# A change to a kernel

A Trainium2 kernel in Tile. Each change is traced through the code before it is run; then its result is given, and at the end why.

## The inputs

From the reference program:

~~~python
D_MODEL = 1024
BATCH = 1
SEQ = 512
DEPTH = 2
PLE_DIM = 256
HEAD_DIM = 64
SB_WIDTH = D_MODEL // 4
SB_HEADS = SB_WIDTH // HEAD_DIM
MLA_WIDTH = D_MODEL // 2
MLA_HEADS = MLA_WIDTH // HEAD_DIM
MLA_NOPE_DIM = 64
MLA_ROPE_DIM = 32
MLA_V_DIM = HEAD_DIM
MLA_Q_RANK = 384
MLA_KV_RANK = 256
CONV_WIDTH = D_MODEL // 4
CONV_K = 3
MIX_WIDTH = SB_WIDTH + MLA_WIDTH + CONV_WIDTH
IN_SIZES = (SB_WIDTH, SB_WIDTH, SB_WIDTH,
            MLA_Q_RANK, MLA_KV_RANK, MLA_ROPE_DIM,
            CONV_WIDTH, CONV_WIDTH, CONV_WIDTH)
IN_WIDTH = sum(IN_SIZES)
D_FF = 2816
Q_BLOCK = 128
ROPE_BASE = 10000.0
EPS = 1e-6
NEG_INF = -1e30
kernel_name = "hybrid_sb_mla_shortconv_macaron"
_drawn_inputs = setup_inputs
def setup_inputs(seed: int = 0) -> dict:
    key = jax.random.key(seed)
    ks = iter(jax.random.split(key, 32))
    def dense(shape, fan_in):
        return jax.random.normal(next(ks), shape, jnp.float32) * fan_in ** -0.5
    def gain(dim):
        return 1.0 + 0.05 * jax.random.normal(next(ks), (DEPTH, dim), jnp.float32)
    x = jax.random.normal(next(ks), (BATCH, SEQ, D_MODEL), jnp.float32)
    p = jax.random.normal(next(ks), (DEPTH, BATCH, SEQ, PLE_DIM), jnp.float32)
    offsets = jax.random.randint(next(ks), (BATCH, 1), 0, 1024, dtype=jnp.int32)
    positions = offsets + jnp.arange(SEQ, dtype=jnp.int32)[None, :]
    return {
        "x": x, "p": p, "positions": positions,
        "g_ffn1_pre": gain(D_MODEL),
        "w1_gate": dense((DEPTH, D_MODEL, D_FF), D_MODEL),
        "w1_up": dense((DEPTH, D_MODEL, D_FF), D_MODEL),
        "w1_down": dense((DEPTH, D_FF, D_MODEL), D_FF),
        "g_ffn1_post": gain(D_MODEL),
        "g_mix_pre": gain(D_MODEL),
        "w_in": dense((DEPTH, D_MODEL, IN_WIDTH), D_MODEL),
        "g_mla_q": gain(MLA_Q_RANK),
        "w_mla_uq": dense((DEPTH, MLA_Q_RANK, MLA_HEADS * (MLA_NOPE_DIM + MLA_ROPE_DIM)), MLA_Q_RANK),
        "g_mla_kv": gain(MLA_KV_RANK),
        "w_mla_ukv": dense((DEPTH, MLA_KV_RANK, MLA_HEADS * (MLA_NOPE_DIM + MLA_V_DIM)), MLA_KV_RANK),
        "w_conv": dense((DEPTH, CONV_K, CONV_WIDTH), CONV_K),
        "w_out": dense((DEPTH, MIX_WIDTH, D_MODEL), MIX_WIDTH),
        "g_mix_post": gain(D_MODEL),
        "g_ffn2_pre": gain(D_MODEL),
        "w2_gate": dense((DEPTH, D_MODEL, D_FF), D_MODEL),
        "w2_up": dense((DEPTH, D_MODEL, D_FF), D_MODEL),
        "w2_down": dense((DEPTH, D_FF, D_MODEL), D_FF),
        "g_ffn2_post": gain(D_MODEL),
        "g_ple_pre": gain(D_MODEL),
        "w_ple_gate": dense((DEPTH, D_MODEL, D_MODEL), D_MODEL),
        "w_ple_proj": dense((DEPTH, PLE_DIM, D_MODEL), PLE_DIM),
        "g_ple_post": gain(D_MODEL),
    }
def setup_inputs(seed=0):
    import zlib
    import numpy as np
    out = dict(_drawn_inputs(seed))
    spreads = {}
    factors = {'g_mla_q': 7.994, 'g_mla_kv': 5.278, 'g_ffn2_post': 2.95, 'g_ple_pre': 3.971}
    for name, (base, spread) in spreads.items():
        noise = np.random.default_rng([zlib.crc32(name.encode()), seed]).standard_normal(out[name].shape)
        drawn = base * np.exp(spread * noise) if base else spread * noise
        out[name] = __import__('jax').numpy.asarray(drawn.astype(out[name].dtype))
    for name, factor in factors.items():
        out[name] = (out[name] * factor).astype(out[name].dtype)
    return out
~~~

## The kernel

This version passes the check below. Parts that the changes do not touch are left out, as marked.

~~~python
import math
from contextlib import ExitStack, contextmanager, nullcontext
from types import SimpleNamespace
import numpy as np
import concourse.bass as bass
import concourse.tile as tile
from concourse import mybir
from concourse._compat import with_exitstack
F32 = mybir.dt.float32
F32R = mybir.dt.float32r
I32 = mybir.dt.int32
AF = mybir.ActivationFunctionType
ALU = mybir.AluOpType
PSUM = bass.MemoryType.PSUM
P = 128
S = 512
D = 1024
DEPTH = 2
NK = D // P
DFF = 2816
NF = DFF // P
TB = S // P
EPS = 1e-6
NEG = -(2.0**100)
HEADS = 8
WBUFS = {"raw": 4, "wh": 8, "wl": 8}
AT_DOWN = (3, 13)
AT_OUT = (9, 18)
AT_PLE = (8, 14)
AT_END = (8, 16)
FIRST = 3
ROW_AT = 5
MORE = 1
PROJ = 8
LAST_POOL = (2, 6)
DIRECT = 2
ON_FFN1 = 'vv gg vg'
ON_FFN2 = 'vv vv vv'
ON_MIX = 'vg vg vg'
ON_PLE = 'vv vg vg'
ON_IN = 'vv'
ON_VT = 'v'
ON_VAL = 'vv'
ON_PAIR = 'gv'
ON_WO1 = 'g'
ON_WO2 = 'v'
E_SPH = 'v'
E_SPL = 'v'
E_WH = 'a'
E_WL = 'g'
E_MH = 'v'
E_PTH = 'a'
E_CU = 'v'
E_CY = 'v'
E_CL = 'g'
E_ROT = 'g'
E_QH = 'a'
E_QL = 'g'
E_KH = 'a'
E_KL = 'g'
E_PART = 'a'
E_PROJ = 'a'
E_NORM = 'avvv'
FOLD = 'kq'
LAST_DOWN = 1
LAST_OUT = 8
LAST_PLE = 2
SLOTS = {"a": 20, "m": 16, "s": 35}
HID_TAGS = {"s": "m" * 8 + "a" * 10 + "s" * 4, "m": "a" * 10 + "s" * 12}
BANKS = {"z": 3, "s": 2, "v": 1, "d": 1, "f": 1}
DENSE = 'zfdszzs'
DENSE_MIX = 'fssd'
KEY_TILES = 4
MIX_ORDER = 'k0 s0 lk s1 s2 lq s3 c0 r0 p0 c1 v0 p1 m0 f4 m1 f5 r1 p2 m2 f7 f6 m3 p3 m4 m5 m6 f3 m7 f0 f2 f1'
DOWN_CHUNKS = ((0, 8), (8, 16), (16, 22))
HALVES = (slice(0, S // 2), slice(S // 2, S))
OUT_ORDER = (0, 1, 6, 7, 2, 3, 4, 5)
EARLY = (6, 4, 4, 6, 4, 4, 5, 5)
WO_ORDER = [int(s[1]) for s in MIX_ORDER.split() if s[0] == "f"], range(NK)
WO_COLS = [], []
for _cols, _order, _late in zip(WO_COLS, WO_ORDER, (0, 1)):
    _w = [8 - EARLY[m] if _late else EARLY[m] for m in _order]
    _cols += [None] * NK
    for _i, _m in enumerate(_order):
        _cols[_m] = sum(_w[:_i]), sum(_w[:_i + 1])
G_COLS = {}
_n = 0
for _name, _w in (
    ("ffn1_pre", 8), ("ffn1_post", 8), ("mix_pre", 8), ("mix_post", 8),
    ("ffn2_pre", 8), ("ffn2_post", 8), ("ple_pre", 8), ("ple_post", 8),
    ("mla_q", 3), ("mla_kv", 2), ("conv", 6),
):
    G_COLS[_name] = _n
    _n += _w
G_N = _n
C_ID, C_MS, C_MM, C_TRI, C_ONE, C_COL = 0, 128, 256, 384, 512, 640
C_N = 644
_TWO_PI = 2 * math.pi
def _centered(v):
    return v - _TWO_PI * round(v / _TWO_PI)
def _constants():
    c = np.zeros((P, C_N), np.float32)
    i = np.arange(P)
    c[:, C_ID:C_ID + P] = np.eye(P)
    c[:, C_MS:C_MS + P] = np.where(i[:, None] >= i[None, :], NEG, 0.0)
    c[:, C_MM:C_MM + P] = np.where(i[None, :] > i[:, None], NEG, 0.0)
    c[:, C_TRI:C_TRI + P] = np.where(i[:, None] >= i[None, :], -1.0, 0.0)
    c[:, C_ONE:C_ONE + P] = -1.0
    c[:, C_COL] = (10000.0 ** (-(i % 16) / 16.0)).astype(np.float32)
    c[:, C_COL + 1] = np.where(i % 32 < 16, -1.0, 1.0)
    c[:, C_COL + 2] = math.pi / 2
    c[:, C_COL + 3] = 1.0
    return c
@with_exitstack
def hybrid_trunk(ctx: ExitStack, tc: tile.TileContext, a: dict, out: bass.AP):
    nc = tc.nc
    V, A, T, G = nc.vector, nc.scalar, nc.tensor, nc.gpsimd
    cst = ctx.enter_context(tc.tile_pool(name="cst", bufs=1))
    wp = ctx.enter_context(tc.tile_pool(name="wp", bufs=1))
    sp = ctx.enter_context(tc.tile_pool(name="sp", bufs=1))
    tp = ctx.enter_context(tc.tile_pool(name="tp", bufs=3))
    ps = ctx.enter_context(tc.tile_pool(name="ps", bufs=1, space=PSUM))
    def slot(dt=F32, name="s", tag="s"):
        return sp.tile([P, S], dt, tag=tag, name=name, bufs=SLOTS[tag])
    def aslot(dt=F32, name="a"):
        return slot(dt, name, "a")
    turn, dense = [0], [DENSE]
    def bank(name="ps", tag=None):
        if tag is None:
            tag = dense[0][turn[0] % len(dense[0])]
            turn[0] += 1
        return ps.tile([P, S], F32, tag=tag, name=name, bufs=BANKS[tag])
    def copy(e, out, in_):
        if e == "a":
            A.copy(out=out, in_=in_)
        else:
            {"v": V, "g": G}[e].tensor_copy(out=out, in_=in_)
    def tt(e, out, in0, in1, op):
        {"v": V, "g": G}[e].tensor_tensor(out=out, in0=in0, in1=in1, op=op)
    def f(ap):
        return ap.bitcast(F32)
    def split(src, tag="s"):
        h, lo = slot(F32R, "h", tag), slot(F32R, "l", tag)
        A.copy(out=h, in_=src)
        V.tensor_tensor(out=lo, in0=src, in1=f(h), op=ALU.subtract)
        return h, lo
    A.preload_act_table_set("silu_and_others")
    gains = cst.tile([P, DEPTH, G_N], F32, name="gains")
    nc.scalar.dma_start(out=gains, in_=a["small"])
    x = [cst.tile([P, S], F32, name=f"x{k}") for k in range(NK)]
    def load_x(*ks):
        for k in ks:
            nc.sync.dma_start(out=x[k], in_=a["x"][:, k, :])
    load_x(0)
    con = cst.tile([P, 4], F32, name="con")
    ones_col = con[:, 3:4]
    ident = cst.tile([P, P], F32, name="ident")
    conr = cst.tile([P, 5 * P], F32R, name="conr")
# ... lines 159 to 163 left out
    def load_constants():
        nc.scalar.dma_start(out=con, in_=a["const"][:, C_COL:C_COL + 4])
        nc.scalar.dma_start(out=ident, in_=a["const"][:, C_ID:C_ID + P])
    def round_constants():
        tri = slot(name="tri")
        nc.scalar.dma_start(out=tri, in_=a["const"][:, C_MS:C_MS + 4 * P])
        A.copy(out=conr[:, 0:P], in_=ident)
        A.copy(out=conr[:, P:5 * P], in_=tri)
    half = cst.tile([P, DEPTH, 2, 8], F32, name="half")
    for l in range(DEPTH):
        for i, n in enumerate(("ffn1_post", "ffn2_post")):
            V.tensor_scalar(out=half[:, l, i, :], in0=gains[:, l, G_COLS[n]:G_COLS[n] + 8],
                            scalar1=0.5, scalar2=None, op0=ALU.mult)
    def gain(l, name, k):
        c = G_COLS[name] + k
        return gains[:, l, c:c + 1]
    def load_w(src, slabs, cols, on="vv"):
        per = S // cols
        return [w for k0 in range(0, slabs, per)
                for w in halves(load_raw(src[:, k0:min(k0 + per, slabs)], cols), on[k0 // per % len(on)])]
    def wtile(tag, n, cols, dt):
        t = wp.tile([P, n * cols], dt, tag=tag, name=tag, padded_shape=[P, S], bufs=WBUFS[tag])
        return t.rearrange("p (a b) -> p a b", a=n)
    def load_raw(src, cols):
        raw = wtile("raw", src.shape[1], cols, F32)
        nc.sync.dma_start(out=raw, in_=src)
        return raw
    def halves(raw, on="v"):
        _, n, cols = raw.shape
        h, lo = wtile("wh", n, cols, F32R), wtile("wl", n, cols, F32R)
        A.copy(out=h, in_=raw)
        (G if on == "g" else V).tensor_tensor(out=lo, in0=raw, in1=f(h), op=ALU.subtract)
        return [(h[:, k], lo[:, k]) for k in range(n)]
    def mm3(o, wh, wl, xh, xl, start, stop):
        T.matmul(o, wh, xh, start=start, stop=False)
        T.matmul(o, wh, xl, start=False, stop=False)
        T.matmul(o, wl, xh, start=False, stop=stop)
    def product(o, w, xs, first=True, cols=slice(0, S), tick=lambda: None, last=True):
        oc = o[:, cols]
        n = len(xs)
        for k in range(n):
            (wh, wl), (xh, xl) = w[k], xs[k]
            kw = dict(skip_group_check=True)
            T.matmul(oc, wh, xh[:, cols], start=first and k == 0, stop=False, **kw)
            T.matmul(oc, wh, xl[:, cols], start=False, stop=False, **kw)
            product.last = T.matmul(oc, wl, xh[:, cols], start=False, stop=last and k == n - 1, **kw)
            tick()
    def start():
        def load(t, c):
            m, j = divmod(t, 2)
            raw[t, c] = load_raw(a["w1_gu"][0, m, j][:, 4 * c:4 * c + 4], P)
        def part(k):
            g = gain(0, "ffn1_pre", k)
            h, lo = xs[k]
            A.activation(out=h, in_=x[k], func=AF.Copy, scale=g)
            V.scalar_tensor_tensor(out=lo, in0=x[k], scalar=g, in1=f(h), op0=ALU.mult, op1=ALU.subtract)
        xs = [(slot(F32R, "xh"), slot(F32R, "xl")) for _ in range(NK)]
        raw, w = {}, {}
        for k, tc_ in enumerate(((0, 0), (1, 0), (0, 1), (1, 1))):
            load(*tc_)
            load_x(k + 1)
        load_x(*range(5, NK))
        load_constants()
        for k, t in enumerate(((0, 0), (1, 0), (0, 1), (1, 1))):
            part(k)
            w[t] = halves(raw[t])
        for k, c in ((4, 0), (6, 1)):
            load(2, c)
            part(k)
            w[2, c] = halves(raw[2, c])
            part(k + 1)
        first = [(w[t, 0] + w[t, 1], bank()) for t in range(3)]
# ... lines 236 to 244 left out
    def rsqrt_cols(o, v4, inv_d, between):
        c0, c1 = 0.703952253, 2.38924456
        a = 0.375 * c0**5
        lam = a**-2
        n = o.shape[1]
        t = lambda name, dt=F32: tp.tile([P, TB], dt, tag=name, name=name)[:, 0:n]
        v, y0, q, z, w = t("r_v"), t("r_y0", I32), t("r_q"), t("r_z"), t("r_w")
        y = f(y0)
        mul, add, sub = ALU.mult, ALU.add, ALU.subtract
        for op, kw in (
            (V.tensor_scalar, dict(out=v, in0=v4, scalar1=inv_d * lam, scalar2=EPS * lam, op0=mul, op1=add)),
# ... lines 256 to 261 left out
            (V.tensor_tensor, dict(out=q, in0=q, in1=z, op=mul)),
            (V.scalar_tensor_tensor, dict(out=w, in0=q, scalar=-1.25 / (0.375 * c0**2), in1=q, op0=add, op1=mul)),
            (V.scalar_tensor_tensor, dict(out=o, in0=w, scalar=1.875 / (0.375 * c0**4), in1=z, op0=add, op1=mul)),
        ):
            op(**kw)
            between()
    class Rstd:
        def __init__(self, dim, cols=slice(0, S), tag="v"):
            self.dim, self.blocks, self.st, self.tag = dim, blocks(cols), None, tag
        def add(self, *sqs, last=False, cols=None):
            for n, sq in enumerate(sqs):
                for b in blocks(cols) if cols else self.blocks:
                    i = self.blocks.index(b)
                    start = self.st is None
                    if start:
                        self.st = bank("st", self.tag)[:, 0:len(self.blocks)]
                    T.matmul(self.st[:, i:i + 1], sq[:, b], ones_col, start=start,
                             stop=last and n == len(sqs) - 1, skip_group_check=True)
        def col(self, between=lambda: None):
            n = len(self.blocks)
            self.rt = tp.tile([P, n], F32, tag=f"rt{n}", name="rt", bufs=4)
            rsqrt_cols(self.rt, self.st, 1.0 / self.dim, between)
            return self.rt
        def row(self, out, tag):
            n = len(self.blocks)
            rb = bank("rb", tag)[:, 0:n * P]
            for b in range(n):
                T.transpose(rb[:, b * P:(b + 1) * P], self.rt[:, b:b + 1].to_broadcast([P, P]), ident)
            A.copy(out=out, in_=rb)
    def rstd(sqs, dim, tag="v"):
        r = Rstd(dim, tag=tag)
        r.add(*sqs, last=True)
        rb = slot(name="rb")
        rt = r.col()
        r.row(rb, tag)
        return rt, rb
    def blocks(cols):
        return [slice(c, c + P) for c in range(cols.start, cols.stop, P)]
    class Squares:
        def __init__(self, cols=slice(0, S), tag="s", tiles=None):
            self.cols, self.tag, self.tiles = cols, tag, tiles
            self.acc, self.last, self.n = None, None, 0
        def tile(self):
            if self.tiles is None:
                return slot(name="sq", tag=self.tag)
            return self.tiles[0 if self.n == 0 else 1 + self.n % (len(self.tiles) - 1)]
        def add(self, src):
            c, t = self.cols, self.tile()
            self.fold()
            A.activation(out=t[:, c], in_=src, func=AF.Square)
            if self.n == 0:
                self.acc = t
            else:
                self.last = t
            self.n += 1
        def fold(self):
            if self.last is not None:
                c = self.cols
                G.tensor_tensor(out=self.acc[:, c], in0=self.acc[:, c], in1=self.last[:, c], op=ALU.add)
                self.last = None
        def parts(self):
            return [t for t in (self.acc, self.last) if t is not None]
    class Entry:
        def __init__(self, l, name, update, row_b, tag):
            self.l, self.name, self.update, self.row_b = l, name, update, row_b
            self.xs = [(slot(F32R, "xh", tag), slot(F32R, "xl", tag)) for _ in range(NK)]
            self.tiles = [slot(name="sq") for _ in range(4)]
            self.sqs = [self.half(HALVES[0])]
        def half(self, c):
            sq = Squares(c, tiles=self.tiles)
            with tc.manual_schedule(engines={V.engine}):
                self.update(0, c)
                for k in range(NK):
                    g = gain(self.l, self.name, k)
                    h, lo = (t[:, c] for t in self.xs[k])
                    ia = A.activation(out=h, in_=x[k][:, c], func=AF.Copy, scale=g)
                    if k + 1 < NK:
                        self.update(k + 1, c)
                    iv = V.scalar_tensor_tensor(out=lo, in0=x[k][:, c], scalar=g, in1=f(h), op0=ALU.mult,
                                                op1=ALU.subtract)
                    sq.add(x[k][:, c])
            sq.fold()
# ... lines 344 to 346 left out
        def products(self, tiles, more=lambda: None):
            ca, cb = HALVES
            with tc.manual_schedule(engines={T.engine}):
                for k in range(NK):
                    for w, o in tiles:
                        product(o, w[k:k + 1], self.xs[k:k + 1], k == 0, ca, last=k == NK - 1)
                    if k == ROW_AT:
                        self.row_b()
            self.sqs.append(self.half(cb))
            for w, o in tiles:
                product(o, w, self.xs, False, cb)
            more()
            r = Rstd(D)
            with tc.issue_after(product.last.ins):
                for sq, c in zip(self.sqs, HALVES):
                    r.add(*sq.parts(), cols=c, last=True)
            self.rb = slot(name="rb")
# ... lines 364 to 366 left out
        def later(self):
            with ExitStack() as e:
                for i in self.tail:
                    e.enter_context(tc.issue_after(i))
                yield
    def finish(ys, sq, last, compute, evac, gcol, nxt, at, xtag="s"):
        rb = slot(name="rbs")
        direct = {m: slot(name="sq") for m in list(last)[-DIRECT:]}
        tiles = [slot(name="sq") for _ in range(3 if len(last) > DIRECT else 0)]
        def evacuate(m, c, o, sqh, parts):
            if m in direct:
                t = direct[m]
                evac(m, c, o)
                A.activation(out=t[:, c], in_=ys[m][:, c], func=AF.Square)
                parts.append(t)
            else:
                evac(m, c, o)
                sqh.add(ys[m][:, c])
# ... lines 385 to 393 left out
        def tick():
            steps[0] += 1
            if steps[0] == at[0]:
                ra.add(*sq.parts(), *sqa.parts(), *pa, last=True)
                ra.col()
            elif steps[0] == at[1]:
                ra.row(rb[:, ca], None)
                rb_.add(*sq.parts())
# ... lines 402 to 411 left out
        def row_b():
            rb_.row(rb[:, cb], None)
        def update(k, c):
            scale(k, c)
            add(k, c)
        def scale(k, c):
            y = ys[k][:, c]
            e = G if k % 2 or nxt is None and k in LAST_POOL else V
            e.tensor_tensor(out=y, in0=y, in1=rb[:, c], op=ALU.mult)
        def add(k, c):
            V.scalar_tensor_tensor(out=x[k][:, c], in0=ys[k][:, c], scalar=gcol(k), in1=x[k][:, c],
                                   op0=ALU.mult, op1=ALU.add)
            if nxt is None:
                nc.sync.dma_start(out=out[:, k, c], in_=x[k][:, c])
        if nxt is None:
            with tc.manual_schedule(engines={V.engine}):
                order = [k for k in range(NK) if k % 2 == 0 and k not in LAST_POOL]
                order += [k for k in range(NK) if k not in order]
                for k in order:
                    scale(k, ca)
                todo = list(order)
                def between():
                    if todo:
                        add(todo.pop(0), ca)
# ... lines 436 to 446 left out
    def ffn(l, idx, state, nxt, xtag="s", early=None):
# ... lines 448 to 450 left out
        def weights(m, j, on="vv"):
            return load_w(a[f"w{idx + 1}_gu"][l, m, j], NK, P, on)
        def activate(m):
            g1, u1 = slot(name="g1"), slot(name="u1")
            V.tensor_tensor(out=g1, in0=banks[m, 0], in1=rb, op=ALU.mult)
            A.activation(out=g1, in_=g1, func=AF.Silu)
            V.tensor_tensor(out=u1, in0=banks[m, 1], in1=rb, op=ALU.mult)
            V.tensor_tensor(out=u1, in0=g1, in1=u1, op=ALU.mult)
            hid.append(split(u1, HID_TAGS[xtag][m]))
        def one(m, j):
            w, b = weights(m, j), bank()
            product(b, w, xs)
            banks[m, j] = b
        def more():
            for t in order[FIRST:FIRST + MORE]:
                with state.later():
                    w = weights(*t)
                banks[t] = bank()
                product(banks[t], w, xs)
# ... lines 470 to 473 left out
        else:
            first = [(weights(*t, on), bank()) for t, on in zip(order[:FIRST], (ON_FFN1, ON_FFN2)[idx].split())]
            state.products(first, more)
            done += MORE
        rb = state.rb
        for t, (_, b) in zip(order, first):
            banks[t] = b
        for i, (m, j) in enumerate(order):
            if (m, j) == (2, 0) and early is not None:
                early()
# ... lines 484 to 488 left out
        def down(m):
            return [w for k0, k1 in DOWN_CHUNKS
                    for w in load_w(a[f"w{idx + 1}_down"][l, m, :, k0:k1, :], k1 - k0, P)]
# ... lines 492 to 499 left out
        def compute(m, c, tick=lambda: None):
            o = bank()
            product(o, w[m], hid, cols=c, tick=tick)
            return o
        for m in last:
            ys[m] = slot(name="y")
        def evac(m, c, o):
            V.tensor_copy(out=ys[m][:, c], in_=o[:, c])
        return finish(ys, sq, last, compute, evac, lambda k: half[:, l, idx, k:k + 1], nxt, AT_DOWN)
    def trig():
# ... lines 510 to 519 left out
        def ts(o, i, s1, op0, s2=None, op1=ALU.bypass):
            V.tensor_scalar(out=o, in0=i, scalar1=s1, scalar2=s2, op0=op0, op1=op1)
        def fma(o, i, s, j):
            V.scalar_tensor_tensor(out=o, in0=i, scalar=s, in1=j, op0=ALU.mult, op1=ALU.add)
        ang, a1, a0, m1, m0, sm, n, r = (slot(name=q) for q in ("ang", "a1", "a0", "m1", "m0", "sm", "nn", "r"))
        V.tensor_copy(out=ang, in_=posi)
        ts(ang, ang, inv, ALU.mult)
        ts(a1, ang, M35, ALU.add, M35, ALU.subtract)
        V.tensor_tensor(out=a0, in0=ang, in1=a1, op=ALU.subtract)
        ts(m1, a1, 2.0**-22, ALU.mult, M23, ALU.add)
        ts(m1, m1, M23, ALU.subtract)
        ts(a1, a1, 2.0**-12, ALU.mult)
        fma(m0, m1, -1024.0, a1)
        ts(sm, m1, t1a, ALU.mult)
        fma(sm, m0, t0a, sm)
        V.tensor_tensor(out=n, in0=sm, in1=a0, op=ALU.add)
        ts(n, n, 1 / _TWO_PI, ALU.mult, M23, ALU.add)
        ts(n, n, M23, ALU.subtract)
        fma(r, n, -c1, sm)
        V.tensor_tensor(out=r, in0=r, in1=a0, op=ALU.add)
        fma(r, n, -c2, r)
        fma(r, m1, t1 - t1a, r)
        fma(r, m0, t0 - t0a, r)
        ts(n, r, 1 / _TWO_PI, ALU.mult, M23, ALU.add)
        ts(n, n, M23, ALU.subtract)
        fma(r, n, -c1, r)
        fma(r, n, -c2, r)
        lim = float(np.nextafter(np.float32(math.pi), np.float32(0)))
        ts(r, r, lim, ALU.min, -lim, ALU.max)
        A.activation(out=sin, in_=r, func=AF.Sin, scale=sign)
        V.scalar_tensor_tensor(out=r, in0=r, scalar=-1.0, in1=r, op0=ALU.mult, op1=ALU.max)
        A.activation(out=cos, in_=r, func=AF.Sin, scale=-1.0, bias=hpi)
    swap = [(i + 16) % 32 for i in range(32)]
    def sb_head(h, q, k, v, mix):
        pr, r0 = h // 2, 64 * (h % 2)
        rows = slice(r0, r0 + 64)
        qh, ql = q[pr]
        kh, kl = k[pr]
        vh, vl = v
        groups = (((1, 0), (3, 384)), ((2, 0),), ((0, 0),))
        widths = (512, 256, 512)
        where, zj = {}, {}
        sph, spl, wh, wl, z = [], [], [], [], []
        def scores(n):
            z.append(bank("z", "z"))
            for j, c0 in groups[n]:
                where[j] = (n, c0)
                zj[j] = z[n][:, c0:c0 + S - j * P]
                ks = slice(j * P, (j + 1) * P)
                qs = slice(j * P, S)
                T.matmul(zj[j][:, 0:P], ident_r, masks_r, start=c0 == 0, stop=False, skip_group_check=True)
                T.matmul(zj[j], kh[rows, ks], qh[rows, qs], start=False, stop=False, skip_group_check=True)
                T.matmul(zj[j], kh[rows, ks], ql[rows, qs], start=False, stop=False, skip_group_check=True)
                T.matmul(zj[j], kl[rows, ks], qh[rows, qs], start=False, stop=True, skip_group_check=True)
        def softplus(n):
            w = widths[n]
            e, s_, hh, ll = aslot(name="e"), aslot(name="s_"), aslot(F32R, "sph"), aslot(F32R, "spl")
            V.tensor_scalar(out=e[:, :w].bitcast(I32), in0=z[n][:, :w].bitcast(I32), scalar1=0x7FFFFFFF,
                            scalar2=None, op0=ALU.bitwise_and)
            A.activation(out=e[:, :w], in_=e[:, :w], func=AF.Exp, scale=-1.0)
            A.activation(out=e[:, :w], in_=e[:, :w], func=AF.Ln, bias=ones_col)
            V.scalar_tensor_tensor(out=s_[:, :w], in0=z[n][:, :w], scalar=0.0, in1=e[:, :w],
                                   op0=ALU.max, op1=ALU.add)
            copy(E_SPH, hh[:, :w], s_[:, :w])
            tt(E_SPL, ll[:, :w], s_[:, :w], f(hh[:, :w]), ALU.subtract)
            sph.append(hh)
            spl.append(ll)
        def after(n):
            for j, _ in groups[n]:
                for j2 in range(j, TB):
                    b, c0 = where[j2]
                    w = S - j2 * P
                    lhs = ntri_r if j2 == j else nones_r
                    o = zj[j][:, (j2 - j) * P:]
                    for t in (sph, spl):
                        T.matmul(o, lhs, t[b][:, c0:c0 + w], start=False, stop=True, skip_group_check=True)
        def weights(n):
            w = widths[n]
            e, hh, ll = aslot(name="w"), aslot(F32R, "wh"), aslot(F32R, "wl")
            A.activation(out=e[:, :w], in_=z[n][:, :w], func=AF.Exp)
            copy(E_WH, hh[:, :w], e[:, :w])
            tt(E_WL, ll[:, :w], e[:, :w], f(hh[:, :w]), ALU.subtract)
            wh.append(hh)
            wl.append(ll)
        scores(0)
        scores(1)
        softplus(0)
        softplus(1)
        scores(2)
        after(0)
        after(1)
        softplus(2)
        weights(0)
        weights(1)
        after(2)
        weights(2)
        pv(wh, wl, where, vh, vl, pr, rows, mix)
    def pv(wh, wl, where, vh, vl, pr, rows, mix):
        o = bank("pv", "v")
        for j in range(TB):
            bnk, c0 = where[j]
            w = S - j * P
            vc = slice(pr * P, (pr + 1) * P)
            mm3(o[:, j * P:], vh[j][:, vc], vl[j][:, vc], wh[bnk][:, c0:c0 + w], wl[bnk][:, c0:c0 + w],
                j == 0, j == TB - 1)
        mh, ml = mix
        copy(E_MH, mh[rows], o[rows])
        V.tensor_tensor(out=ml[rows], in0=o[rows], in1=f(mh[rows]), op=ALU.subtract)
    MSCALE = 96.0**-0.5
    def mla_head(q, k, vh, vl, pr, rows, mix):
        qh, ql = q
        kh, kl = k
        groups = (((3, 0),), ((2, 0), (0, 384)), ((1, 0),))
        col = {3: 0, 2: 1, 0: 2, 1: 3}
        mx = tp.tile([P, TB], F32, tag="mx", name="mx")
        sm = tp.tile([P, TB], F32, tag="sm", name="sm")
        prob = {}
        for grp in groups:
            s, es = bank("s", "z"), aslot(name="es")
            c_0 = col[grp[0][0]]
            cs = slice(c_0, c_0 + len(grp))
            for i, c0 in grp:
                w = (i + 1) * P
                o = s[:, c0:c0 + w]
                prob[i] = es[:, c0:c0 + w]
                t = slice(i * P, (i + 1) * P)
                T.matmul(o[:, w - P:], ident_r, maskm_r, start=c0 == 0, stop=False, skip_group_check=True)
                T.matmul(o, qh[0:96, t], kh[0:96, 0:w], start=False, stop=False, skip_group_check=True)
                T.matmul(o, qh[0:96, t], kl[0:96, 0:w], start=False, stop=False, skip_group_check=True)
                T.matmul(o, ql[0:96, t], kh[0:96, 0:w], start=False, stop=True, skip_group_check=True)
            for i, c0 in grp:
                V.tensor_reduce(out=mx[:, col[i]:col[i] + 1], in_=s[:, c0:c0 + (i + 1) * P],
                                axis=mybir.AxisListType.X, op=ALU.max)
            V.tensor_scalar(out=mx[:, cs], in0=mx[:, cs], scalar1=-MSCALE, scalar2=None, op0=ALU.mult)
            for i, c0 in grp:
                c = col[i]
                A.activation(out=prob[i], in_=s[:, c0:c0 + (i + 1) * P], func=AF.Exp,
                             bias=mx[:, c:c + 1], scale=MSCALE, accum_out=sm[:, c:c + 1])
            V.reciprocal(out=sm[:, cs], in_=sm[:, cs])
            for i, _ in grp:
                r = sm[:, col[i]:col[i] + 1]
                if E_NORM[i] == "a":
                    A.activation(out=prob[i], in_=prob[i], func=AF.Copy, scale=r)
                else:
                    (G if E_NORM[i] == "g" else V).tensor_scalar(out=prob[i], in0=prob[i], scalar1=r, scalar2=None,
                                                                 op0=ALU.mult)
        tgroups = (((2, 0),), ((3, 0), (1, 128)), ((0, 0),))
        where, wh, wl = {}, [], []
        for n, grp in enumerate(tgroups):
            pt = bank("pt", "s")
            for j, c0 in grp:
                where[j] = (n, c0)
                for i in range(j, TB):
                    o = c0 + (i - j) * P
                    T.transpose(pt[:, o:o + P], prob[i][:, j * P:(j + 1) * P], ident)
            w = c0 + S - j * P
            hh, ll = aslot(F32R, "pth"), aslot(F32R, "ptl")
            copy(E_PTH, hh[:, :w], pt[:, :w])
            V.tensor_tensor(out=ll[:, :w], in0=pt[:, :w], in1=f(hh[:, :w]), op=ALU.subtract)
            wh.append(hh)
            wl.append(ll)
        pv(wh, wl, where, vh, vl, pr, rows, mix)
    def mixer(l, state, nxt):
        xs = state.xs
        dense[0] = DENSE_MIX
        def in_tile(m, tag=None):
            w = load_w(a["win_f"][l, m], NK, P, ON_IN)
            o = bank("in", tag)
            product(o, w, xs)
            return o
        def scaled(o, r, name="c"):
            c = slot(name=name)
            V.tensor_tensor(out=c, in0=o, in1=r, op=ALU.mult)
            return c
        def latent(ms, name):
            hs, sq = [], Squares()
            for j, m in enumerate(ms):
                c = scaled(in_tile(m), rb)
                g = gain(l, name, j)
                h, lo = slot(F32R, "ch"), slot(F32R, "cl")
                A.activation(out=h, in_=c, func=AF.Copy, scale=g)
                V.scalar_tensor_tensor(out=lo, in0=c, scalar=g, in1=f(h), op0=ALU.mult, op1=ALU.subtract)
                hs.append((h, lo))
                sq.add(c)
            if name[4] in FOLD:
                sq.fold()
            return hs, rstd(sq.parts(), P * len(ms), "d")
        q, kk = [], []
        first = [(load_w(a["win_f"][l, m], NK, P, on), bank("in", t))
                 for m, t, on in zip((5, 6, 7, 8)[:FIRST], "zzzf", ON_MIX.split())]
        rest = []
        def more():
            for m, t in ((5, "z"), (6, "z"), (7, "z"), (8, "f"))[FIRST:]:
                with state.later():
                    w = load_w(a["win_f"][l, m], NK, P)
                rest.append(bank("in", t))
                product(rest[-1], w, xs)
        state.products(first, more)
        rt, rb = state.rt, state.rb
        for i in range(4):
            o = first[i][1] if i < FIRST else rest[i - FIRST]
            if i < 2:
                c = slot(name="c")
                V.scalar_tensor_tensor(out=c, in0=o, scalar=0.125, in1=rb, op0=ALU.mult, op1=ALU.mult)
                q.append(split(c, "m"))
            else:
                kk.append(split(scaled(o, rb), "m"))
        vt = [bank("vt") for _ in range(TB)]
        for k0, k1 in ((0, 3), (3, 6), (6, 8)):
            w = load_w(a["win_t"][l, :, k0:k1, :], k1 - k0, 288, ON_VT)
            for b in range(TB):
                ob = vt[b][:, 0:288]
                ts_ = slice(b * P, (b + 1) * P)
                for k in range(k0, k1):
                    wh_, wl_ = w[k - k0]
                    T.matmul(ob, xs[k][0][:, ts_], wh_, start=(k == 0), stop=False)
                    T.matmul(ob, xs[k][0][:, ts_], wl_, start=False, stop=False)
                    T.matmul(ob, xs[k][1][:, ts_], wh_, start=False, stop=(k == NK - 1))
        vsh, vsl = ([slot(F32R, n).rearrange("p (b c) -> p b c", b=2) for _ in range(2)] for n in ("vsh", "vsl"))
        vh = [vsh[b // 2][:, b % 2] for b in range(TB)]
        vl = [vsl[b // 2][:, b % 2] for b in range(TB)]
        krt = tp.tile([P, TB, 32], F32, tag="krt", name="krt", bufs=1)
        for b in range(TB):
            o = vt[b]
            r = rt[:, b:b + 1]
            A.activation(out=vh[b], in_=o[:, 0:256], func=AF.Copy, scale=r)
            V.scalar_tensor_tensor(out=vl[b], in0=o[:, 0:256], scalar=r, in1=f(vh[b]),
                                   op0=ALU.mult, op1=ALU.subtract)
            V.tensor_scalar(out=krt[:, b], in0=o[:, 256:288], scalar1=r, scalar2=None, op0=ALU.mult)
        halves = {}
        def mix(k):
            if k not in halves:
                halves[k] = slot(F32R, "mh", "m"), slot(F32R, "ml", "m")
            return halves[k]
        def conv(j):
            c = scaled(in_tile(9 + j), rb)
            u, y, b = slot(name="u"), slot(name="cy"), slot(name="cb")
            V.tensor_tensor(out=u, in0=in_tile(11 + j), in1=rb, op=ALU.mult)
            tt(E_CU, u, u, c, ALU.mult)
            V.tensor_scalar(out=y, in0=u, scalar1=gain(l, "conv", 3 * j + 2), scalar2=None, op0=ALU.mult)
            for i in (1, 0):
                n = 2 - i
                V.scalar_tensor_tensor(out=y[:, n:], in0=u[:, :S - n], scalar=gain(l, "conv", 3 * j + i),
                                       in1=y[:, n:], op0=ALU.mult, op1=ALU.add)
            V.tensor_tensor(out=b, in0=in_tile(13 + j), in1=rb, op=ALU.mult)
            tt(E_CY, y, y, b, ALU.mult)
            mh, ml = mix(6 + j)
            A.copy(out=mh, in_=y)
            tt(E_CL, ml, y, f(mh), ALU.subtract)
        ckv, cq, vm, keys, norms = [], [], [], [], {}
        def rotary_key(_):
            o = bank("krp")
            for b in range(TB):
                T.transpose(o[0:32, b * P:(b + 1) * P], krt[:, b], ident)
            kr, krs = slot(name="kr"), slot(name="krs")
            A.copy(out=kr[0:32], in_=o[0:32])
            V.stream_shuffle(out=krs[0:32], in_=kr[0:32], mask=swap)
            V.tensor_tensor(out=kr[0:32], in0=kr[0:32], in1=cos[0:32], op=ALU.mult)
            V.tensor_tensor(out=krs[0:32], in0=krs[0:32], in1=sin[0:32], op=ALU.mult)
            V.tensor_tensor(out=kr[0:32], in0=kr[0:32], in1=krs[0:32], op=ALU.add)
            keys[:] = [(aslot(F32R, "kh"), aslot(F32R, "kl")) for _ in range(KEY_TILES)]
            for kh, kl in keys:
                A.copy(out=kh[64:96], in_=kr[0:32])
                V.tensor_tensor(out=kl[64:96], in0=kr[0:32], in1=f(kh[64:96]), op=ALU.subtract)
        def latents(n):
            if n == "k":
                hs, (norms["kt"], norms["k"]) = latent((0, 1), "mla_kv")
                ckv.extend(hs)
            else:
                hs, (_, norms["q"]) = latent((2, 3, 4), "mla_q")
                cq.extend(hs)
        def values(_):
            wv = load_w(a["ukv_v"][l], 2, 512, ON_VAL)
            for b in range(TB):
                o = bank("vm")
                vmh, vml = slot(F32R, "vmh"), slot(F32R, "vml")
                ts_ = slice(b * P, (b + 1) * P)
                for k in range(2):
                    h, lo = ckv[k]
                    T.matmul(o, h[:, ts_], wv[k][0], start=(k == 0), stop=False)
                    T.matmul(o, h[:, ts_], wv[k][1], start=False, stop=False)
                    T.matmul(o, lo[:, ts_], wv[k][0], start=False, stop=(k == 1))
                r = norms["kt"][:, b:b + 1]
                A.activation(out=vmh, in_=o, func=AF.Copy, scale=r)
                V.scalar_tensor_tensor(out=vml, in0=o, scalar=r, in1=f(vmh), op0=ALU.mult, op1=ALU.subtract)
                vm.append((vmh, vml))
        rope = {}
        def rotary(g):
            uqw = load_w(a["uq_r"][l, :, g], 3, P)
            o = bank("qr", "d")
            for k in range(3):
                mm3(o, *uqw[k], *cq[k], k == 0, k == 2)
            qr, qs = scaled(o, norms["q"], "qr"), slot(name="qs")
            V.stream_shuffle(out=qs, in_=qr, mask=swap)
            V.tensor_tensor(out=qr, in0=qr, in1=cos, op=ALU.mult)
            V.tensor_tensor(out=qs, in0=qs, in1=sin, op=ALU.mult)
            rope[g] = qr, qs
        heads = {}
        def project(pr):
            g, p2 = int(pr) // 2, int(pr) % 2
            rq_b, rkv_b = norms["q"], norms["k"]
            qr, qs = rope[g]
            w = load_w(a["pair"][l, pr], 5, P, ON_PAIR)
            qo = bank("qo", "d")
            for k in range(3):
                mm3(qo, *w[k], *cq[k], k == 0, k == 2)
            qs_ = []
            for j in range(2):
                rows = slice(64 * j, 64 * j + 64)
                r32 = slice(32 * (2 * p2 + j), 32 * (2 * p2 + j) + 32)
                qf, qh, ql = slot(name="qf"), slot(F32R, "qh"), slot(F32R, "ql")
                V.tensor_tensor(out=qf[0:64], in0=qo[rows], in1=rq_b[rows], op=ALU.mult)
                tt(E_ROT, qf[64:96], qr[r32], qs[r32], ALU.add)
                copy(E_QH, qh[0:96], qf[0:96])
                tt(E_QL, ql[0:96], qf[0:96], f(qh[0:96]), ALU.subtract)
                qs_.append((qh, ql))
            ko = bank("ko", "d")
            for k in range(2):
                mm3(ko, *w[3 + k], *ckv[k], k == 0, k == 1)
            for j in range(2):
                rows = slice(64 * j, 64 * j + 64)
                kf = slot(name="kf")
                V.tensor_tensor(out=kf[0:64], in0=ko[rows], in1=rkv_b[rows], op=ALU.mult)
                kh, kl = keys[(2 * pr + j) % KEY_TILES]
                copy(E_KH, kh[0:64], kf[0:64])
                tt(E_KL, kl[0:64], kf[0:64], f(kh[0:64]), ALU.subtract)
                heads[2 * pr + j] = qs_[j], (kh, kl)
        def mla(h):
            pr, j = h // 2, h % 2
            mla_head(*heads[h], *zip(*vm), pr, slice(64 * j, 64 * j + 64), mix(2 + pr))
        def sb(h):
            sb_head(h, q, kk, (vh, vl), mix(h // 2))
        part, wo = {}, {}
        def wo_slabs(m, late):
            c0, c1 = WO_COLS[late][m]
            for c in range(c0 // 4, -(-c1 // 4)):
                if (late, c) not in wo:
                    n = min(4, max(WO_COLS[late])[1] - 4 * c)
                    wo[late, c] = load_w(a[f"wo_{'ab'[late]}"][l, :, 4 * c:4 * c + n], n, P, (ON_WO1, ON_WO2)[late])
            return [wo[late, c // 4][c % 4] for c in range(c0, c1)]
        def out_first(m):
            ks = [mix(k) for k in OUT_ORDER[:EARLY[m]]]
            o = bank("wo", "f")
            product(o, wo_slabs(m, 0), ks)
            part[m] = slot(name="part")
            copy(E_PART, part[m], o)
        table = tc.keep_in_program_order(A.preload_act_table_set("natural_log_exp_and_others"))
        with tc.issue_after(table.ins):
            for step in MIX_ORDER.split():
                fn = dict(s=sb, m=mla, f=out_first, p=project, r=rotary, c=conv, l=latents, v=values, k=rotary_key)[step[0]]
                fn(int(step[1]) if step[1].isdigit() else step[1])
        sq = Squares()
        dense[0] = DENSE
        ks = {m: [mix(k) for k in OUT_ORDER[EARLY[m]:]] for m in range(NK)}
        for m in range(NK - LAST_OUT):
            o = bank("wo")
            product(o, wo_slabs(m, 1), ks[m])
            V.tensor_tensor(out=part[m], in0=o, in1=part[m], op=ALU.add)
# ... lines 878 to 881 left out
        def compute(m, c, tick=lambda: None):
            o = bank("wo")
            product(o, w[m], ks[m], cols=c, tick=tick)
            return o
        def evac(m, c, o):
            V.tensor_tensor(out=ys[m][:, c], in0=o[:, c], in1=ys[m][:, c], op=ALU.add)
        return finish(ys, sq, last, compute, evac, lambda k: gain(l, "mix_post", k), nxt, AT_OUT)
    def ple(l, state, nxt):
        xs = state.xs
        pin, proj = [], []
        for j in range(2):
            t = aslot(name="p")
            nc.sync.dma_start(out=t, in_=a["p"][l, :, j])
            pin.append(split(t, "a"))
        def project(m):
            if m % 4 == 0:
                project.w = load_w(a["ple_proj"][l, m // 4], 8, P)
            o = bank()
            product(o, project.w[m % 4 * 2:m % 4 * 2 + 2], pin)
            t = aslot(name="pp")
            copy(E_PROJ, t, o)
            proj.append(t)
        def weights(m, on="vv"):
            return load_w(a["ple_gate"][l, m], NK, P, on)
        def evac(m, c, o):
            g1, y = slot(name="g1"), ys[m][:, c]
            V.tensor_tensor(out=g1[:, c], in0=o[:, c], in1=rb[:, c], op=ALU.mult)
            A.activation(out=g1[:, c], in_=g1[:, c], func=AF.Sigmoid)
            evac.last = V.tensor_tensor(out=y, in0=proj[m][:, c], in1=g1[:, c], op=ALU.mult)
        sq, ys = Squares(), proj
# ... lines 912 to 916 left out
        for m in range(NK - LAST_PLE):
            if m < FIRST:
                o = first[m][1]
            else:
                w, o = weights(m), bank()
                product(o, w, xs)
            evac(m, slice(0, S), o)
            sq.add(ys[m])
        last = range(NK - LAST_PLE, NK)
        w = {m: weights(m) for m in last}
        def compute(m, c, tick=lambda: None):
            o = bank()
            product(o, w[m], xs, cols=c, tick=tick)
            return o
        return finish(ys, sq, last, compute, evac, lambda k: gain(l, "ple_post", k), nxt, AT_PLE if nxt else AT_END, "m")
    cos = cst.tile([P, S], F32, name="cos")
    sin = cst.tile([P, S], F32, name="sin")
# ... lines 934 to 939 left out
def _tiles(w):
    l, kk, mm = w.shape
    return w.reshape(l, kk // P, P, mm // P, P).transpose(0, 3, 2, 1, 4)
def _layout(i):
    L = DEPTH
# ... lines 945 to 974 left out
def kernel(**inputs):
    import concourse.bacc as bacc
    from concourse.bass_utils import run_bass_kernel_spmd
    arrays = _layout({k: np.asarray(v) for k, v in inputs.items()})
    nc = bacc.Bacc("TRN2", target_bir_lowering=False, num_devices=1)
    aps = {
        k: nc.dram_tensor(f"in_{k}", v.shape, mybir.dt.from_np(v.dtype), kind="ExternalInput").ap()
        for k, v in arrays.items()
    }
    out = nc.dram_tensor("out", (P, NK, S), F32, kind="ExternalOutput").ap()
    with tile.TileContext(nc, schedule_with_timeline_sim=True) as tc:
        hybrid_trunk(tc, aps, out)
    r = run_bass_kernel_spmd(nc, [{f"in_{k}": v for k, v in arrays.items()}], core_ids=[0])
# ... lines 988 to 990 left out
~~~

## The check

Each version is built for the chip and then run in the instruction-level simulator with its race detector on. The run must end, and the outputs must be finite and agree with the reference within bounds. A version can fail by a data race, a semaphore race, a deadlock, NaN or inf, wrong values, a read of memory that it has not written, or a refusal by the build. The simulator fills memory that was never written with NaN and refuses most reads of bytes that still belong to an earlier tile. Tile gives a tile its slot at its first write; tiles of one tag take their slots in the order in which the code first writes them, while other ready work may be reordered; a deadlock over slots is found when the kernel is built.

## Change 1, to the kernel above

~~~diff
--- before.py
+++ after.py
@@ -23,7 +23,7 @@
 EPS = 1e-6
 NEG = -(2.0**100)
 HEADS = 8
-WBUFS = {"raw": 4, "wh": 8, "wl": 8}
+WBUFS = {"raw": 4, "wh": 8, "wl": 8,"tw":3}
 AT_DOWN = (3, 13)
 AT_OUT = (9, 18)
 AT_PLE = (8, 14)
@@ -65,7 +65,7 @@
 LAST_DOWN = 1
 LAST_OUT = 8
 LAST_PLE = 2
-SLOTS = {"a": 20, "m": 16, "s": 35}
+SLOTS = {"a": 20, "m": 16, "s": 32}
 HID_TAGS = {"s": "m" * 8 + "a" * 10 + "s" * 4, "m": "a" * 10 + "s" * 12}
 BANKS = {"z": 3, "s": 2, "v": 1, "d": 1, "f": 1}
 DENSE = 'zfdszzs'
@@ -827,7 +827,7 @@
             for j in range(2):
                 rows = slice(64 * j, 64 * j + 64)
                 r32 = slice(32 * (2 * p2 + j), 32 * (2 * p2 + j) + 32)
-                qf, qh, ql = slot(name="qf"), slot(F32R, "qh"), slot(F32R, "ql")
+                qf, qh, ql = wp.tile([P, S], F32, tag="tw", name="qf", bufs=3), slot(F32R, "qh"), slot(F32R, "ql")
                 V.tensor_tensor(out=qf[0:64], in0=qo[rows], in1=rq_b[rows], op=ALU.mult)
                 tt(E_ROT, qf[64:96], qr[r32], qs[r32], ALU.add)
                 copy(E_QH, qh[0:96], qf[0:96])
@@ -838,7 +838,7 @@
                 mm3(ko, *w[3 + k], *ckv[k], k == 0, k == 1)
             for j in range(2):
                 rows = slice(64 * j, 64 * j + 64)
-                kf = slot(name="kf")
+                kf = wp.tile([P, S], F32, tag="tw", name="kf", bufs=3)
                 V.tensor_tensor(out=kf[0:64], in0=ko[rows], in1=rkv_b[rows], op=ALU.mult)
                 kh, kl = keys[(2 * pr + j) % KEY_TILES]
                 copy(E_KH, kh[0:64], kf[0:64])
~~~

### Trace

1. Hunks in order.
- `WBUFS` gains `"tw":3`. `wtile` is only called with "raw", "wh" and "wl", so the entry is never looked up.
- `SLOTS["s"]` falls from 35 to 32. This touches every default-tag `slot()` in pool `sp`.
- `qf` in `project` moves from tag "s" to pool `wp`, tag "tw", `[P, S]` F32, `bufs=3`.
- `kf` makes the same move.

2. Space. A `[P, S]` fp32 tile is 2048 bytes per partition. "tw" adds 3 × 2048 = 6144 and "s" loses 6144, so the total is unchanged.

3. Can "tw" cycle? In `project(0)` the first writes are qf0, qf1, kf0, kf1. kf1 needs a freed slot, such as qf0's, released after `copy(E_QH, qh[0:96], qf[0:96])` and `tt(E_QL, ql[0:96], ...)`. Those need "s" slots for `qh`, `ql`, and in `project(2)` and `project(3)` the copy for `kf` waits on readers of `keys[...]` in earlier `mla` steps. All come earlier in program order, so "tw" alone forms no cycle.

4. Unwritten reads. `qf[0:64]` and `qf[64:96]` are written before `qf[0:96]` is read, and `kf[0:64]` before its read. Engines, partitions and dtype are as before, with the tiles still in SBUF, which GpSimd may access.

5. Does any phase need more than 32 "s" tiles at once? The move relieves only `project`; every other phase simply loses three slots. The caller of `ffn` and parts of `ffn`, `finish` and `products` are left out, so only printed lines are counted.

6. FFN entered with `xtag="s"`, gate/up phase. `xs` holds 16, `rb` 1, `Entry.tiles` 4 until the `r.add` calls. `HID_TAGS["s"]` sends m = 0..17 to "m" and "a", and m = 18..21 to "s". At `activate(21)`: three earlier pairs (6), `u1`, the new pair (2), with `xs` and `rb` gives at most 16 + 1 + 6 + 2 + 2 = 27. This fits.

7. Same FFN, down phase and `finish`. `hid` holds 8 in "s", `ys` 8, `sq` up to 3, `rbs` 1, `direct` 1 (`LAST_DOWN = 1`), `tiles` 0: 21. The next `Entry` first writes `xs[k]` inside `half(HALVES[0])`. With tag "s" that adds 16 + 4. `ys[k]` is read again by `update(k, cb)` in the second `half`, so it stays. `hid` is released after the last `compute`, which needs no new "s" tile. Forced: 8 + 16 + 1 + 4 = 29, plus up to 3 + 1 square tiles if they are still unread. `rb_.add(*sq.parts())` in `tick` releases `sq` before then; `direct` may remain until `row_b`: 30. Below 32.

8. FFN entered with `xtag="m"`. `HID_TAGS["m"]` places 12 pairs, 24 tiles, in "s" (m = 10..21). During `activate(21)`: 22 + `rb` + `g1`/`u1` + 2 = 27, and `g1` is dead before the split.

9. Its down phase. Every `product(o, w, hid)` reads all 22 pairs, so the 24 tiles stay until the final `compute(m, cb)` of m = 7. `ys` collects `slot(name="y")`: 7 for m = 0..6, since `LAST_DOWN = 1`, giving 31. `Squares` takes `acc` at n = 0, giving 32, and holds it until `rb_.add(*sq.parts())` in `tick`. At n = 1 a second `sq` tile is needed alongside `acc`.

10. Running it, assuming the left-out loop calls `sq.add` per m as `ple` does in print. At m = 5: 24 + 6 `ys` + `acc` = 31, and the new `sq` tile makes 32. In `add`, `fold()` consumes the previous `last` without needing the new tile, so that slot is freed. At m = 6: `ys[6]` needs a slot while `last` from m = 5 waits for the `fold()` in the next `add`. That GpSimd fold depends only on its square, so it can run: 24 + 7 + 1 = 32. The square tile for m = 6 is then number 33.

11. Could anything release? `hid` is released after `compute(7, cb)`. The `sq` object passed to `finish` and `ys[m] = slot(name="y")` show the holdings. `ra.add(*sq.parts(), *sqa.parts(), *pa, last=True)` is a TensorE group issued from `tick` at step `AT_DOWN[0] = 3` of a 22-step product. It reads `acc`, `last`, and `direct[7]`, which is computed from `ys[7]`. Live at that point in program order: 24 + 8 + 2 + 1 = 35, matching the old constant exactly. `ra.row(rb[:, ca], None)` at step 13 would add one more.

12. Can reordering save it? TensorE could run `compute(7, cb)` ahead of `ra.add`, once `compute(7, ca)` is issued. That needs only PSUM banks and weights. The products for m = 0..6 need `ys[0..6]`, or banks held unevacuated. `DENSE` offers 7 banks in use (z 3, f 1, d 1, s 2). The "s" first writes go in code order: a y and an sq tile for each m up to 6, then the stalled sq. After that point only two banks are needed, for `compute(7, ca)` and `compute(7, cb)`. If the scheduler issues these past the stalled `ra.add`, `hid` frees 24 slots. However, `bank("st")` uses tag "v" and is no obstacle, so this escape exists on the printed lines; lines 385 to 393 and 402 to 411, which may pin the order, are left out.

13. Weighing. "tw" closes at steps 3 and 4, and space is even. Program-order demand on "s" reaches 35 against 32, in a phase that the move does not relieve. Passing depends on TensorE work being hoisted past `ra.add`, and the mixer, with its long-lived latents, values and `part` tiles, also loses a net slot or more. A slot deadlock found at build is the forecast, with a pass by reordering as the alternative.

Verdict before the run: it deadlocks (chance of passing: 30 in 100).

### Result

The version deadlocked.

~~~text
DeadlockException: Deadlock detected!
Tile wh_13055 (needed by I-13057, InstTensorCopy from kernel.py::194) is waiting for a slot of tag 'wh' (without tag= or offset=, a tile's tag is its name) of pool 'wp' (bufs=8); all of that tag's slots are held by wh_12747, wh_12753, wh_12759, wh_12765, wh_12771, wh_12777, wh_13042, wh_13048.
Tile raw_13280 (needed by I-13281, InstDMACopy from kernel.py::189) is waiting for a slot of tag 'raw' (without tag= or offset=, a tile's tag is its name) of pool 'wp' (bufs=4); all of that tag's slots are held by raw_13053, raw_13059, raw_13066, raw_13072.
Tile y_12781 (needed by I-12852, InstTensorCopy from kernel.py::507) is waiting for a slot of tag 's' of pool 'sp' (bufs=32); all of that tag's slots are held by h_11063, h_11147, h_11231, h_11315, h_11399, h_11483, h_11567, h_11651, h_11735, h_11819, h_11903, h_11987, l_11064, l_11148, l_11232, l_11316, l_11400, l_11484, l_11568, l_11652, l_11736, l_11820, l_11904, l_11988, sq_12095, y_12094, y_12201, y_12308, y_12416, y_12524, y_12632, y_12740.
If the tiles on a line above must be live at the same time, raise bufs= for their tag or give some of them another tag.
  line 985, in kernel: with tile.TileContext(nc, schedule_with_timeline_sim=True) as tc:
~~~

## Trying a fix

Steps 9 to 11 found this fault. `y_12781` is `ys[7]`; the 32 holders are twelve `h`, twelve `l`, seven `y` and `sq_12095`. The `wh` and `raw` lines follow from it. A repair must free three "s" slots here; `xs` has left "m" by then.

~~~diff
--- before.py
+++ after.py
@@ -67,5 +67,5 @@
 LAST_PLE = 2
 SLOTS = {"a": 20, "m": 16, "s": 32}
-HID_TAGS = {"s": "m" * 8 + "a" * 10 + "s" * 4, "m": "a" * 10 + "s" * 12}
+HID_TAGS = {"s": "m" * 8 + "a" * 10 + "s" * 4, "m": "a" * 10 + "s" * 10 + "m" * 2}
 BANKS = {"z": 3, "s": 2, "v": 1, "d": 1, "f": 1}
 DENSE = 'zfdszzs'
~~~

Pairs 20 and 21 go to "m", so the down phase needs 20 + 8 + `acc` + `direct` + `rb` = 31 of 32 in "s". Pair 20 must wait until the last gate/up product frees `xs`; that product needs only banks and weights, so no cycle is expected. Space is unchanged. Layer 0's mixer likely passed with 32 already, as the stall lies in the "m" variant, likely layer 1. Left-out lines remain the risk. Chance of passing: 86 in 100.

The patched version passed the check.

The run confirms that four fewer `hid` tiles in "s" are enough; the patched version was not run on a chip. It cures the fault for the check and keeps "tw" and `"s": 32`. Pairs 20 and 21 now wait for `xs` to leave "m", an overlap given up. "must free three" is not shown: the patch frees four. That the `wh` and `raw` lines "follow from it" rests on left-out lines.

## Why change 1 failed

Tiles that must be live together need that many slots of their tag, a rule that the message itself gives. A long-lived set such as `hid` cannot be released by a product that waits, even indirectly, on a new tile of the same tag when no other slot of that tag can come free. Before the change 35 slots covered this phase. The slots moved to "tw" serve `project` alone, so the down phase lost three and gained none.

On a chip. The build stops while the instructions are being ordered, so no program exists and nothing reaches a chip.

The trace in hindsight. The forecast was right, by the right cause. Steps 9 and 11 decided it. The total of 35 at `ra.add` holds only if the left-out down loop leaves a second `sq` tile, which the message does not list. With the one `sq` tile that it lists, the count there is 24 + 8 + 1 + 1 = 34, still above 32.

Step 12's escape did not hold in the whole kernel: "this escape exists on the printed lines". No reordering released the 24 `hid` tiles, and the build deadlocked. That step rested on left-out lines of `finish`.

Step 10 guessed at the left-out down loop and made "the square tile for m = 6" number 33. The message names the m = 7 `y` tile as the waiter, so "then the stalled sq" in step 12 is wrong too, and only steps 9 and 11 of the "Steps 9 to 11" that the try credits hold.

Step 7 said that the last `compute` "needs no new" tile of tag "s". That is the assumption of step 12 and likely fails in the same way, since `ra.add` in `tick` reads the `direct` square. It did no harm there, because that count is 21.

Step 13's shortage in the mixer was never counted. The patched version passed with 32 slots in "s", so no such shortage stops the build.

To carry over. When a shared tag's slot count is cut to pay for tiles moved to a new tag, recount the live tiles of that tag in every phase, not only the phase that was relieved. Start where a long-lived set such as `hid` is released only by a product that may wait on a new tile of the same tag.
